# Hybrid layer: gated recurrence, rotary attention, gated merge, normalisation, feed-forward network

A Trainium2 kernel in Tile, and a series of changes to it. Each change is traced through the code, then its result is given.

The kernel runs one layer over 256 tokens, with each operand of the weight products split into a high and a low float32r part so that three partial products stand for one product. plan() fixes the order of 89 weight loads; stage() brings one into a raw tile and splits it on the scalar and vector engines into tiles of whi and wlo, four slots each (the two held blocks go to s8 slots instead), and fetch() pops the results from ready in that order. Some large products use seven quarter products instead of eight, with mixed weight blocks summed beforehand in DRAM by DMAs issued from gpsimd. Two PSUM pools, mm and aux, hold four banks each. Dependencies between tiles give the semaphores, and manual_schedule blocks fix the written order on the engines they name.

## The inputs

The reference program's inputs, by name, type and shape:

~~~text
x: float32 [1, 256, 1024]
w_in: float32 [1, 1024, 9216]
lb_logits: float32 [2, 1024]
hgrn_norm_w: float32 [1, 1024]
w_branch_a: float32 [1, 1024, 1024]
w_branch_b: float32 [1, 1024, 1024]
b_gate: float32 [1, 2048]
w_out: float32 [1, 1024, 1024]
ln1_w: float32 [1, 1024]
ln1_b: float32 [1, 1024]
w_ffn_in: float32 [1, 1024, 5632]
w_ffn_down: float32 [1, 2816, 1024]
ln2_w: float32 [1, 1024]
ln2_b: float32 [1, 1024]
~~~

## The kernel

This version passes the check below. Parts that the changes do not touch are left out, as marked.

~~~python
import math
from contextlib import ExitStack
import numpy as np
import concourse.bass as bass
import concourse.tile as tile
from concourse import mybir
from concourse._compat import with_exitstack
F32 = mybir.dt.float32
F32R = mybir.dt.float32r
U32 = mybir.dt.uint32
AF = mybir.ActivationFunctionType
ALU = mybir.AluOpType
PSUM = bass.MemoryType.PSUM
P = 128
T = 256
NT = T // P
D = 1024
KC = D // P
H = 8
FF = 2816
NF = FF // P
LEVELS = 7
ALPHA = 2.0 ** 0.25
LN_EPS = 1e-5
RMS_EPS = 1e-6
SCALE = P ** -0.5
NEG = -1e30
LOOKAHEAD = 3
GATES = (0, 1, 2, 3, )
PROJECTIONS = (0, 1, 2, 3, )
FIRST = ((768, 512), (768, 512), (1280,))
WARM = 10
EARLY = 4
HOLD_IN = 2
KQ = 8
KW = 16
PRODUCTS = (11, "u1", "u2", "u3", 22, "u4", 21)
GATE_PRODUCTS = (11, "u1", "u3", "u2", 21, 22, "u4")
GATES_BEHIND = (0, 2, 4, 5)
SUMS_WITH = (2, 3, 4, 5, 6, 7, 8, 10, 9, 11, 12, 13, 14, 15, 16, 26,
             38, 39, 40, 41, 56, 57, 58, 59, 60, 61, 62, 63, 64, 65, 66, 67)
SUMS = (("u3", 12), ("u1", 11), ("u2", 11), ("u3", 22, "add"), ("u1", 12, "add"), ("u4", 21),
        ("u2", "u3", "add"), ("u4", "u2", "add"))
C_COS = 0
C_SIN = C_COS + T
C_CAUSAL = C_SIN + T
C_MASK = C_CAUSAL + 3 * P
C_END = C_MASK + LEVELS * P
ORDER = np.concatenate([np.arange(P), np.arange(T - 1, P - 1, -1)])
def shape_constants():
    c = np.zeros((P, C_END), np.float32)
    i = np.arange(P)
    c[:, C_CAUSAL:C_CAUSAL + P] = np.where(i[None, :] <= i[:, None], 0.0, NEG)
    c[:, C_CAUSAL + 2 * P:C_MASK] = np.where(i[None, :] >= i[:, None], 0.0, NEG)
    half = P // 2
    inv = np.float32(10000.0) ** (-np.arange(half, dtype=np.float32) / np.float32(half))
    ang = np.arange(T, dtype=np.float32)[:, None] * inv.astype(np.float32)[None, :]
    cos = np.cos(ang.astype(np.float64)).astype(np.float32)[ORDER].T
    sin = np.sin(ang.astype(np.float64)).astype(np.float32)[ORDER].T
    c[:, C_COS:C_COS + T] = np.concatenate([cos, cos], 0)
    c[:, C_SIN:C_SIN + T] = np.concatenate([-sin, sin], 0)
    for l in range(LEVELS):
        n = 2 ** l
        b, r = i >> (l + 1), (i >> l) & 1
        m = (b[:, None, None, None] == np.arange(64 // n)[None, None, :, None]) & \
            (r[:, None, None, None] == np.arange(2)[None, :, None, None]) & np.ones((1, 1, 1, n), bool)
        c[:, C_MASK + l * P:C_MASK + (l + 1) * P] = m.reshape(P, P)
    return np.concatenate([np.eye(P, dtype=np.float32), c], 1)
def plan():
    blocks, steps = [], []
    def block(*key):
        if key not in blocks:
            blocks.append(key)
        return blocks.index(key)
    def add(w, k0, kn, c0, n, held=False):
        steps.append((block(w, k0, kn, c0 if isinstance(c0, tuple) else (c0,), n), kn, held))
    def quarter(w, k0, c0, b):
        if isinstance(b, str):
            return w, k0, c0, b
        i, j = divmod(b, 10)
        return block(w, k0 + (i - 1) * KQ // 2, KQ // 2, (c0 + (j - 1) * 512,), 512)
    def summed(*groups):
        return [(quarter(*g, op[0]), quarter(*g, op[1]), len(op) == 3) for op in SUMS for g in groups]
    def feat(w, c0, n):
        for c in range(c0, c0 + n, 256):
            add(w, 0, 8, c, 256)
    def tok(w, c0, n):
        for c in range(c0, c0 + n, 512):
            add(w, 0, 4, c, 512)
            add(w, 4, 4, c, 512)
    feat("w_in", 0, 1024)
    tok("w_in", 2048, 1024)
    feat("w_in", 8192, 1024)
    for n, b in enumerate(GATE_PRODUCTS):
        steps.append((quarter("w_in", 0, 3072, b), KQ // 2, False))
        if n in GATES_BEHIND:
            feat("w_in", 7168 + 256 * GATES_BEHIND.index(n), 256)
    for n, b in enumerate(GATE_PRODUCTS):
        steps.append((quarter("w_in", 0, 6144, b), KQ // 2, False))
        if n in GATES_BEHIND:
            i, c = divmod(GATES_BEHIND.index(n), 2)
            feat("w_in", 5120 - 1024 * i + 256 * c, 256)
    for c in range(512, 1024, 256):
        feat("w_in", 5120 + c, 256)
        feat("w_in", 4096 + c, 256)
    feat("w_branch_a", 0, 1024)
    feat("w_branch_b", 0, 1024)
    for k in range(0, KC, 2):
        add("w_out", k, 2, 0, 1024)
    for j in range(0, EARLY, 2):
        for k in range(0, KC, 4):
            add("w_ffn_in", k, 4, (j * P, FF + j * P), 256, j < HOLD_IN)
    for j in range(EARLY, NF, 2):
        add("w_ffn_in", 0, 8, j * P, 256)
        add("w_ffn_in", 0, 8, FF + j * P, 256)
    for b in PRODUCTS:
        for k in range(0, KW, KQ):
            steps.append((quarter("w_ffn_down", k, 0, b), KQ // 2, False))
    for k in range(KW, NF, 2):
        add("w_ffn_down", k, 2, 0, 1024)
    sums = summed(("w_in", 0, 3072)) + summed(("w_in", 0, 6144)) + summed(*(("w_ffn_down", k, 0) for k in range(0, KW, KQ)))
    return blocks, steps, sums
@with_exitstack
def hybrid_layer_kernel(ctx: ExitStack, tc, x, xw, vecs, wts, ln1_w, ln1_b, ln2_w, ln2_b, consts, out):
    nc = tc.nc
    pool = lambda name, bufs, **kw: ctx.enter_context(tc.tile_pool(name=name, bufs=bufs, **kw))
    cp = pool("cp", 1)
    wraw = pool("wraw", 3)
    whi = pool("whi", 4)
    wlo = pool("wlo", 4)
# ... lines 131 to 133 left out
    klp = scan.enter_context(tc.tile_pool(name="klp", bufs=1))
    hd2 = scan.enter_context(tc.tile_pool(name="hd2", bufs=2))
    mm = pool("mm", 4, space=PSUM)
    aux = pool("aux", 4, space=PSUM)
    def slot(name, dt=F32):
        return big.tile([P, 2048], dt, tag="s8", name=name)
    def r32(ap):
        return ap.bitcast(F32)
    class Pair:
        def __init__(self, name):
            self.parts = [slot(f"{name}{i}", F32R).rearrange("p (k u t) -> p k u t", k=KC // 2, u=2)
                          for i in range(2)]
        def __getitem__(self, key):
            u, ks, ts = key
            if isinstance(ks, int):
                i, ks = divmod(ks, KC // 2)
            else:
                i, k0 = divmod(ks.start, KC // 2)
                ks = slice(k0, k0 + ks.stop - ks.start)
            return self.parts[i][:, ks, u, ts]
        def both(self, k):
            i, k = divmod(k, KC // 2)
            return self.parts[i][:, k, :, :]
    class Part:
        def __init__(self, pair, u):
            self.pair, self.u = pair, u
        def __getitem__(self, key):
            return self.pair[self.u, key[1], key[2]]
    _, loads, sums = plan()
    mixed_weights = {}
    def source(at):
        if not isinstance(at, tuple):
            return wts[at]
        if at not in mixed_weights:
            mixed_weights[at] = tc.dram_tile([P, 2048], F32, name=f"{at[3]}_{at[2]}_{at[1]}")
        return mixed_weights[at]
    ready = []
    state = {"next": 0}
    def split(dst_h, dst_l, src):
        nc.scalar.copy(dst_h, src)
        nc.vector.tensor_sub(dst_l, src, r32(dst_h))
    def ks_of(pieces):
        at = np.cumsum((0,) + tuple(pieces))
        return [slice(int(a), int(b)) for a, b in zip(at[:-1], at[1:])]
    def stage(pieces=None, eng=nc.vector):
        i = state["next"]
        if i >= len(loads):
            return
        state["next"] += 1
        at, k, held = loads[i]
        src = source(at).rearrange("p (k c) -> p k c", k=k)
        view = lambda z: z.rearrange("p (k c) -> p k c", k=k)
        home, tag = (late, "late") if state.get("four") and i % 4 == 0 else (wraw, "raw")
        raw = view(home.tile([P, 2048], F32, tag=tag, name=f"raw{i}"))
        if held:
            h, l = view(slot(f"wh{i}", F32R)), view(slot(f"wl{i}", F32R))
        else:
            h = view(whi.tile([P, 2048], F32R, tag="h", name=f"wh{i}"))
            l = view(wlo.tile([P, 2048], F32R, tag="l", name=f"wl{i}"))
        for ks in ks_of(pieces or (k,)):
            load = nc.sync.dma_start(raw[:, ks, :], src[:, ks, :])
            if i < EARLY:
                tc.keep_in_program_order(load)
            nc.scalar.copy(h[:, ks, :], raw[:, ks, :])
            yield
            eng.tensor_sub(l[:, ks, :], raw[:, ks, :], r32(h[:, ks, :]))
            yield
        ready.append((h, l))
        for _ in range(SUMS_WITH.count(i)):
            sum_weights(r32(l[:, 0, 0:1]))
    mark = cp.tile([P, 1], F32, tag="mark", name="mark")
    ticks = cp.tile([P, len(sums)], F32, tag="ticks", name="ticks")
    def sum_weights(behind):
        n = len(SUMS_WITH) - len(sums)
        dst, src, add = sums.pop(0)
        tick = ticks[:, n:n + 1]
        nc.vector.tensor_copy(tick, behind)
        tc.keep_in_program_order(nc.gpsimd.tensor_tensor(mark, tick, tick, op=ALU.add))
        more = dict(accum_op=ALU.add, max_dma_last_dim=2048) if add else {}
        tc.keep_in_program_order(nc.gpsimd.dma_start(source(dst), source(src), **more))
    def fetch(ahead=LOOKAHEAD):
        while state["next"] < len(loads) and len(ready) < 1 + ahead:
            list(stage())
        return ready.pop(0)
    def prefetch(n):
        for _ in range(n):
            list(stage())
    xTr = slot("xTr").rearrange("p (k t) -> p k t", k=KC)
    xP = Pair("xP")
    xTh, xTl = Part(xP, 0), Part(xP, 1)
    vec = cp.tile([P, 5 * H], F32, tag="vec", name="vec")
    ident = cp.tile([P, P], F32, tag="ident", name="ident")
    cst = klp.tile([P, C_END], F32, tag="cst", name="cst")
# ... lines 227 to 230 left out
    ones = klp.tile([P, P], F32R, tag="ones", name="ones")
    half = cp.tile([P, 4], F32, tag="half", name="half")
    nw = vec[:, 16:24]
    bg = vec[:, 24:40]
    lb = cp.tile([P, 2 * H], F32, tag="lb", name="lb")
    def lower_bounds():
        lbm = cp.tile([P, 4 * H], F32, tag="lbm", name="lbm")
        nc.vector.tensor_max(lbm[:, 0:H], vec[:, 0:H], vec[:, H:2 * H])
        nc.vector.tensor_sub(lbm[:, H:2 * H], vec[:, 0:H], lbm[:, 0:H])
        nc.vector.tensor_sub(lbm[:, 2 * H:3 * H], vec[:, H:2 * H], lbm[:, 0:H])
        lbe = cp.tile([P, 4 * H], F32, tag="lbe", name="lbe")
        nc.scalar.activation(lbe[:, 0:2 * H], lbm[:, H:3 * H], AF.Exp)
        nc.vector.tensor_add(lbe[:, 2 * H:3 * H], lbe[:, 0:H], lbe[:, H:2 * H])
        nc.vector.reciprocal(lbe[:, 3 * H:4 * H], lbe[:, 2 * H:3 * H])
        nc.vector.tensor_mul(lb[:, 0:H], lbe[:, 0:H], lbe[:, 3 * H:4 * H])
        nc.vector.tensor_scalar(lb[:, H:2 * H], lb[:, 0:H], -1.0, 1.0, op0=ALU.mult, op1=ALU.add)
    def feat_pair(name, ah=None, al=None, p=mm):
        ah, al = (xTh, xTl) if ah is None else (ah, al)
        wh, wl = fetch()
        ps = p.tile([P, 2, T], F32, tag="mm" if p is mm else "aux", name=name)
        for f in range(2):
            feat_steps(ps[:, f, :], wh, wl, f, ah, al, range(KC))
        return ps
    def wide_pair(name, p, tag, a, ahead=LOOKAHEAD):
        wh, wl = fetch(ahead)
        pss = []
        for f in range(2):
            ps = p.tile([P, 2, T], F32, tag=tag, name=f"{name}{f}")
            wcol = slice(f * P, (f + 1) * P)
            for k in range(KC):
                nc.tensor.matmul(ps, wh[:, k, wcol], a.both(k), start=(k == 0), stop=False)
                nc.tensor.matmul(ps[:, 0, :], wl[:, k, wcol], a[0, k, slice(0, T)],
                                 start=False, stop=(k == KC - 1))
            pss.append(ps)
        return pss
    def wide_sum(pss, dst):
        for f, z in enumerate(pss):
            nc.scalar.copy(dst[f], z[:, 1, :])
            nc.vector.tensor_add(dst[f], z[:, 0, :], dst[f])
    def block_product(ps, lh, ll, wh, wl, first=True, last=True):
        for k in range(KQ // 2):
            go = dict(skip_group_check=not (first and last))
            nc.tensor.matmul(ps, lh[:, k, :], wh[:, k, :], start=first and k == 0, stop=False, **go)
            nc.tensor.matmul(ps, lh[:, k, :], wl[:, k, :], start=False, stop=False, **go)
            nc.tensor.matmul(ps, ll[:, k, :], wh[:, k, :], start=False, stop=k == KQ // 2 - 1, **go)
    def differences(a, s, h, l):
        for i, (n, m) in enumerate(((a(1, 0), a(1, 4)), (a(0, 0), a(1, 0)))):
            nc.vector.tensor_sub(s[:, i], n, m)
        split(h[:, 0:2], l[:, 0:2], s)
        yield
        nc.vector.tensor_sub(s[:, 0], a(0, 0), s[:, 0])
        nc.vector.tensor_sub(s[:, 1], a(0, 4), s[:, 0])
        split(h[:, 2:4], l[:, 2:4], s)
        yield
    mixed4 = lambda z: z.rearrange("p (i k t) -> p i k t", i=4, k=KQ // 2)
    def feat_steps(ps, wh, wl, f, ah, al, ks, k0=0):
        wcol = slice(f * P, (f + 1) * P)
        for k in ks:
            kk = k0 + k
            nc.tensor.matmul(ps, wh[:, k, wcol], ah[:, kk, :], start=(kk == 0), stop=False)
            nc.tensor.matmul(ps, wh[:, k, wcol], al[:, kk, :], start=False, stop=False)
            nc.tensor.matmul(ps, wl[:, k, wcol], ah[:, kk, :], start=False, stop=(kk == KC - 1))
    def first_k(k, pieces):
        raw = slot(f"first{k}")
        if k % 2 == 0:
            first[:] = [p.tile([P, 2048], F32R, tag=t, name=f"w{t}f{k}") for p, t in ((whi, "h"), (wlo, "l"))]
        h, l = [z[:, k % 2 * D:(k % 2 + 1) * D] for z in first]
        at = 0
        for n, c in enumerate(pieces):
            tc.keep_in_program_order(nc.sync.dma_start(raw[:, at:at + c], xw[:, k, at:at + c]))
            if n == 0:
                split(xTh[:, k, :], xTl[:, k, :], raw[:, 0:T])
            cs = slice(max(at, T) - T, at + c - T)
            split(h[:, cs], l[:, cs], raw[:, T + cs.start:T + cs.stop])
            at += c
        nc.gpsimd.tensor_copy(xTr[:, k, :], raw[:, 0:T])
        return h, l
    first = []
    def feat_first(pss, k, wh, wl):
        for f0 in range(0, H, 4):
            for f in range(f0, f0 + 4):
                wcol = slice(f * P, (f + 1) * P)
                nc.tensor.matmul(pss[f], wh[:, wcol], xTh[:, k, :], start=(k == 0), stop=False)
                nc.tensor.matmul(pss[f], wh[:, wcol], xTl[:, k, :], start=False, stop=False)
                if k > 2:
                    nc.tensor.matmul(pss[f], wl[:, wcol], xTh[:, k, :], start=False, stop=(k == KC - 1))
            for f in range(f0, f0 + 4 if k < 3 else f0):
                wcol = slice(f * P, (f + 1) * P)
                nc.tensor.matmul(pss[f], wl[:, wcol], xTh[:, k, :], start=False, stop=False)
    def tok_chunk(name, evac):
        pss = [mm.tile([P, 512], F32, tag="mm", name=f"{name}_{t}") for t in range(NT)]
# ... lines 322 to 336 left out
    def forget(h, ps):
        nc.scalar.activation(Kt[:, :, h, :], by_half(ps), AF.Sigmoid, scale=-1.0)
        nc.scalar.activation(Fg[:, :, h, :], by_half(ps), AF.Sigmoid)
        nc.vector.tensor_scalar(Fg[:, :, h, :], Fg[:, :, h, :], lb[:, H + h:H + h + 1], lb[:, h:h + 1],
                                op0=ALU.mult, op1=ALU.add)
    ET = mybir.EngineType
    with tc.manual_schedule(engines={ET.PE, ET.DVE, ET.Activation}):
        act = cp.tile([P, 2], F32, tag="act", name="act")
# ... lines 345 to 347 left out
        warm = aux.tile([P, P], F32, tag="aux", name="warm")
# ... lines 349 to 352 left out
        hf = [p.tile([P, T], F32, tag=t, name=f"hf{f}") for f, (p, t) in enumerate([(mm, "mm")] * 4 + [(aux, "aux")] * 4)]
# ... lines 354 to 361 left out
    for j in range(4):
# ... lines 363 to 366 left out
        sg = hd2.tile([P, 2, T], F32, tag="sg", bufs=3, name=f"sgq{j}")
# ... lines 368 to 379 left out
    def free_view(ap, offset, dims):
        return bass.AP(ap.tensor, ap.offset + offset, [ap.ap[0]] + dims)
    def earlier(z, n, h0=0, nh=H):
        return free_view(z, h0 * P, [[H * P + n, NT], [P, nh], [2 * n, 64 // n], [1, n]])
    def later(z, n, h0=0, nh=H):
        return free_view(z, h0 * P + n, [[H * P - n, NT], [P, nh], [2 * n, 64 // n], [1, n]])
    def fold(dst, src, tmp):
        lo, hi = slice(0, P // 2), slice(P // 2, P)
        nc.scalar.copy(tmp[lo], src[hi])
        nc.vector.tensor_add(src[lo], src[lo], tmp[lo])
        nc.scalar.copy(dst[lo], src[lo])
        nc.vector.tensor_sub(dst[hi], src[lo], r32(dst[lo]))
    def hgrn_steps():
# ... lines 393 to 398 left out
        for g in range(4):
            ps = aux.tile([P, 4, P], F32, tag="aux", name=f"sd{g}")
# ... lines 401 to 409 left out
        for l in range(LEVELS):
            n = 2 ** l
            nb = 64 // n
            KL = klp.tile([P, H, P], F32, tag="kl", name=f"kl{l}")
# ... lines 414 to 420 left out
            for g in range(2):
                ps = aux.tile([P, 4, P], F32, tag="aux", name=f"sc{l}_{g}")
# ... lines 423 to 444 left out
        SL = klp.tile([P, H, P], F32, tag="kl", name="SL")
        for g in range(2):
            ps = aux.tile([P, 4, P], F32, tag="aux", name=f"sc7_{g}")
# ... lines 448 to 454 left out
        for g in range(2):
            for u in range(NT):
                ps = aux.tile([P, 4, P], F32, tag="aux", name=f"o{g}{u}")
# ... lines 458 to 463 left out
                sq = hd2.tile([P, 4, P], F32, tag="sg", bufs=3, name=f"sq{g}{u}")
                st = sm.tile([P, 12], F32, tag="ost", name=f"ost{g}{u}")
# ... lines 466 to 474 left out
            for j in range(2):
                h0 = 4 * g + 2 * j
                pt = aux.tile([P, 2, T], F32, tag="aux", name=f"ot{g}{j}")
# ... lines 478 to 481 left out
                for a in range(2):
# ... lines 483 to 486 left out
                    nc.vector.scalar_tensor_tensor(yl, pt[:, a, :], nw[:, h:h + 1], r32(yh),
                                                   op0=ALU.mult, op1=ALU.subtract)
        yield
    class Steps:
        def __init__(self):
            self.gens = []
        def step(self, n=1):
            for _ in range(n):
                while self.gens:
                    try:
                        next(self.gens[0])
                        break
                    except StopIteration:
                        self.gens.pop(0)
        def drain(self):
            while self.gens:
                self.step()
    side = Steps()
    yah, yal, yP = [], [], []
    side.gens.append(hgrn_steps())
    side.step()
    for c in range(2):
        for _ in tok_chunk(f"hi{c}", lambda t, ps: nc.scalar.copy(hv[:, t, c * 512:(c + 1) * 512], ps)):
            pass
        side.step((1, 0)[c])
    hgs = slot("hgs").rearrange("p (t d) -> p t d", t=NT)
    lo, hi = slice(0, 512), slice(512, D)
    def quad_stage(name, ah, al, sh, sl, dst, final):
        plain = lambda t, k: (ah[:, k:k + KQ // 2, t * P:(t + 1) * P], al[:, k:k + KQ // 2, t * P:(t + 1) * P])
        mixed = lambda i: (sh[:, i], sl[:, i])
        b = [mm.tile([P, 512], F32, tag="mm", name=f"{name}{i}") for i in range(4)]
        p = hd2.tile([P, 512], F32, tag="sg", bufs=3, name=f"{name}p")
        block_product(b[0], *plain(0, 0), *fetch())
        nc.scalar.copy(p, b[0])
        yield
        block_product(b[1], *mixed(0), *fetch())
        nc.vector.tensor_sub(dst[:, 0, hi], b[1], p)
        block_product(b[2], *mixed(1), *fetch())
        nc.scalar.copy(dst[:, 1, hi], b[2])
        yield
        block_product(b[3], *mixed(2), *fetch())
        nc.vector.tensor_sub(dst[:, 1, lo], p, b[3])
        nc.vector.tensor_sub(dst[:, 1, hi], b[3], dst[:, 1, hi])
        block_product(b[0], *plain(0, 4), *fetch(), first=False)
        final(dst[:, 0, lo], b[0])
        nc.vector.tensor_add(dst[:, 1, hi], dst[:, 1, hi], dst[:, 0, hi])
        final(dst[:, 1, hi])
        yield
        block_product(b[3], *mixed(3), *fetch(), first=False)
        nc.vector.tensor_add(dst[:, 0, hi], dst[:, 0, hi], b[3])
        final(dst[:, 0, hi])
        yield
        block_product(b[2], *plain(1, 4), *fetch(), first=False)
        nc.vector.tensor_add(dst[:, 1, lo], dst[:, 1, lo], b[2])
        final(dst[:, 1, lo])
    def plain_copy(z, src=None):
        if src is not None:
            nc.scalar.copy(z, src)
    def gate_pair(g, name, b0, j, p=mm):
        cs = range(2 * j, 2 * j + 2)
        if g is gb or j in GATES:
            wide_sum(wide_pair(f"{name}{j}", p, "mm" if p is mm else "aux", xP), [g[:, c, :] for c in cs])
            ps = g[:, 2 * j:2 * j + 2, :]
        else:
            ps = feat_pair(f"{name}{j}", p=p)
        for f, c in enumerate(cs):
            nc.scalar.activation(g[:, c, :], ps[:, f, :], AF.Sigmoid, bias=bg[:, b0 + c:b0 + c + 1])
# ... lines 554 to 572 left out
    def rope_pair(nm, dst, j, p=mm):
# ... lines 574 to 576 left out
        tmp = hd2.tile([P, 2, T], F32, tag="sg", bufs=3, name=f"rt{nm}{j}")
# ... lines 578 to 587 left out
    def spared(i):
        if not spares:
            spares.append(klp.tile([P, 2, 3 * P], F32, tag="kl", name="ms"))
        return spares[0][:, i, :]
    def moba_head(h):
        ps = mm.tile([P, 3 * P], F32, tag="mm", name=f"s{h}")
        nc.tensor.matmul(ps[:, 0:P], qT[:, h, 0:P], kT[:, h, 0:P], start=True, stop=True)
        nc.tensor.matmul(ps[:, P:3 * P], qT[:, h, P:T], kT[:, h, :], start=True, stop=True)
        s = hd2.tile([P, 3 * P], F32, tag="ms", name=f"ms{h}") if h % 4 < 2 else spared(h % 4 - 2)
        st = sm.tile([P, 8], F32, tag="st", bufs=4, name=f"st{h}")
# ... lines 598 to 607 left out
        pt = aux.tile([P, 3 * P], F32, tag="aux", name=f"pt{h}")
        for b in range(3):
            nc.tensor.transpose(pt[:, b * P:(b + 1) * P], p[:, b * P:(b + 1) * P], ident)
        pT = hd2.tile([P, P], F32, tag="pT", name=f"pT{h}")
        both = hd2.tile([P, 2, T], F32R, tag="sg", bufs=3, name=f"pTp{h}")
# ... lines 613 to 616 left out
        po = aux.tile([P, T], F32, tag="aux", name=f"po{h}")
# ... lines 618 to 623 left out
    def moba_heads():
        heads = [moba_head(h) for h in range(H)]
        next(heads[0])
        for i in range(H):
            if i < H - 1:
                next(heads[i + 1])
            next(heads[i])
            yield
# ... lines 632 to 645 left out
    for j in range(4):
        side.step()
        cs = slice(2 * j, 2 * j + 2)
        if j in PROJECTIONS:
            z = hd2.tile([P, 2, T], F32, tag="sg", bufs=3, name=f"za{j}s")
# ... lines 651 to 655 left out
    scan.close()
    late = pool("late", 1)
    gate = pool("gate", 1)
    mTh = slot("mTh", F32R).rearrange("p (k t) -> p k t", k=KC)
    mTl = slot("mTl", F32R).rearrange("p (k t) -> p k t", k=KC)
    kept = gate.tile([P, 2, 512], F32, tag="kept", name="kept")
    def zb_pair(j, ordered):
        z = kept[:, j % 2, :].rearrange("p (f t) -> p f t", f=2)
        more = stage() if ordered else iter(())
        wide_sum(wide_pair(f"zb{j}", mm, "mm", yb, 0 if ordered else LOOKAHEAD), [z[:, f, :] for f in range(2)])
        next(more, None)
        cs = slice(2 * j, 2 * j + 2)
        nc.vector.tensor_mul(gb[:, cs, :], z, gb[:, cs, :])
        nc.vector.tensor_add(ga[:, cs, :], ga[:, cs, :], gb[:, cs, :])
        next(more, None)
        split(mTh[:, cs, :], mTl[:, cs, :], ga[:, cs, :])
        list(more)
    for j in range(1):
        zb_pair(j, False)
    def bcast(name, w, b):
        t = slot(name).rearrange("p (a d) -> p a d", a=2)
        nc.gpsimd.dma_start(t[:, 0, :], w[0].partition_broadcast(P))
        nc.gpsimd.dma_start(t[:, 1, :], b[0].partition_broadcast(P))
        return t
    def rows_pass(parts, lhs, t, tiles, ktot, onto=False):
        ts = slice(t * P, (t + 1) * P)
        lh, ll = lhs
        for ps, n0 in parts:
            ns = slice(n0, n0 + ps.shape[1])
            for k0, wh, wl in tiles:
                for k in range(2):
                    kk = k0 + k
                    go = dict(skip_group_check=onto)
                    nc.tensor.matmul(ps, lh(kk)[:, ts], wh[:, k, ns], start=(kk == 0), stop=False, **go)
                    nc.tensor.matmul(ps, lh(kk)[:, ts], wl[:, k, ns], start=False, stop=False, **go)
                    nc.tensor.matmul(ps, ll(kk)[:, ts], wh[:, k, ns], start=False, stop=(kk == ktot - 1), **go)
    def layer_norm(name, t, parts, res, wb, r, store=None, made=()):
        stats = sm.tile([P, len(parts), 6], F32, tag="bst", name=f"{name}s{t}")
        for i, (ps, n0) in enumerate(parts):
            ns = slice(n0, n0 + ps.shape[1])
            if n0 // 512 in made:
                nc.vector.tensor_add(r[:, ns], r[:, ns], ps)
            else:
                nc.vector.scalar_tensor_tensor(r[:, ns], res[:, ns], ALPHA, ps, op0=ALU.mult, op1=ALU.add)
            nc.vector.bn_stats(stats[:, i, :], r[:, ns])
        ag = sm.tile([P, 4], F32, tag="bag", name=f"{name}a{t}")
        nc.vector.bn_aggr(ag[:, 0:2], stats)
        nc.vector.tensor_scalar(ag[:, 2:3], ag[:, 1:2], LN_EPS, None, op0=ALU.add)
        nc.gpsimd.tensor_tensor(ag[:, 3:4], ag[:, 2:3], half[:, 0:1], op=ALU.pow)
        halves = [slice(0, 512), slice(512, D)]
        for ns in halves:
            nc.vector.scalar_tensor_tensor(r[:, ns], r[:, ns], ag[:, 0:1], wb[:, 0, ns],
                                           op0=ALU.subtract, op1=ALU.mult)
        for ns in halves:
            nc.vector.scalar_tensor_tensor(r[:, ns], r[:, ns], ag[:, 3:4], wb[:, 1, ns],
                                           op0=ALU.mult, op1=ALU.add)
            if store is not None:
                nc.sync.dma_start(store[:, ns], r[:, ns])
    def row_parts(name, widths, n0=0):
        parts = []
        for i, (p, w) in enumerate(widths):
            parts.append((p.tile([P, w], F32, tag="aux" if p is aux else "mm", name=f"{name}{i}"), n0))
            n0 += w
        return parts
    xr = slot("xr").rearrange("p (t d) -> p t d", t=NT)
    nc.gpsimd.dma_start(xr, x.rearrange("(t p) d -> p t d", p=P))
    wb1 = bcast("wb1", ln1_w, ln1_b)
    x1 = slot("x1").rearrange("p (t d) -> p t d", t=NT)
    x1p = Pair("x1p")
    ah, al = [], []
    def more_a():
        i = len(ah)
        ah.append(slot(f"ah{i}", F32R).rearrange("p (k t) -> p k t", k=KC))
        al.append(slot(f"al{i}", F32R).rearrange("p (k t) -> p k t", k=KC))
    more_a()
    araw = [slot("araw0").rearrange("p (k t) -> p k t", k=KC)]
    def norm1(t):
        layer_norm("n1", t, pss[t], xr[:, t, :], wb1, x1[:, t, :])
    def norm1_transpose(t):
        ts = slice(t * P, (t + 1) * P)
        for g in range(2):
            ps = mm.tile([P, 4, P], F32, tag="mm", name=f"x1t{t}{g}")
            for a in range(4):
                k = 4 * g + a
                nc.tensor.transpose(ps[:, a, :], x1[:, t, k * P:(k + 1) * P], ident)
            ks = slice(4 * g, 4 * g + 4)
            split(x1p[0, ks, ts], x1p[1, ks, ts], ps)
    class FfnEarly:
        def __init__(self, t, j, first, second):
            self.t, self.j, self.w = t, j, (first, second)
            self.ts = slice(t * P, (t + 1) * P)
            self.ps = mm.tile([P, 2, 256], F32, tag="mm", name=f"fe{j}{t}")
        def product(self, q):
            (wh, wl), ps, ts = self.w[q], self.ps, self.ts
            for k in range(4):
                kk = 4 * q + k
                nc.tensor.matmul(ps, x1p[0, kk, ts], wh[:, k, :], start=(kk == 0), stop=False)
                nc.tensor.matmul(ps, x1p[1, kk, ts], wh[:, k, :], start=False, stop=False)
                nc.tensor.matmul(ps, x1p[0, kk, ts], wl[:, k, :], start=False, stop=(kk == KC - 1))
        def silu(self):
            self.sg = gate.tile([P, 256], F32, tag=f"sg{self.j % 4}", name=f"se{self.j}{self.t}")
            nc.scalar.activation(self.sg, self.ps[:, 0, :], AF.Silu)
            nc.vector.tensor_mul(self.sg, self.sg, self.ps[:, 1, :])
        def transpose(self):
            pt = aux.tile([P, 2, P], F32, tag="aux", name=f"fet{self.j}{self.t}")
            for a in range(2):
                nc.tensor.transpose(pt[:, a, :], self.sg[:, a * P:(a + 1) * P], ident)
            js = slice(self.j, self.j + 2)
            nc.scalar.copy(araw[0][:, js, self.ts], pt)
            if self.t == 0:
                split(ah[0][:, js, self.ts], al[0][:, js, self.ts], pt)
# ... lines 767 to 806 left out
    def mixed_a(n):
        if n == 0:
            spare.extend(unit(slot(f"s{x}", F32R)) for x in "hl")
            spare.append(unit(gate.tile([P, 2048], F32R, tag="sb", name="sb")))
# ... lines 811 to 822 left out
    def difference(n, m, part):
        if m == 0:
            return (ah, al)[part][n][:, 0:KQ // 2, P:T]
        if n == 0:
            return spare[part][:, m]
        return spare[part][:, 0] if m == 1 else spare[2][:, 2 * part + m - 2]
    state["four"] = True
    room = slot("room").rearrange("p (i f t) -> p i f t", i=4, f=2)
    for j in range(EARLY, NF, 2):
        n = j // 2 % 2
        both = []
        if j in (KQ, KW):
            mixing = mixed_a(j // KQ - 1)
        for i, (nm, p, tag) in enumerate([("g", mm, "mm"), ("u", aux, "aux")]):
            pss = wide_pair(f"f{nm}{j}", p, tag, x1p)
            s = room[:, 2 * i + n, :, :]
            for f, ps in enumerate(pss):
                nc.scalar.copy(s[:, f, :], ps[:, 1, :])
                nc.vector.tensor_add(s[:, f, :], ps[:, 0, :], s[:, f, :])
            if i == 0:
                nc.scalar.activation(s, s, AF.Silu)
            both.append(s)
            if j in (KQ, KW):
                next(mixing)
        i, k = divmod(j, KC)
        if i == len(ah):
            more_a()
        if j == KQ:
            araw.append(slot("araw1").rearrange("p (k t) -> p k t", k=KC))
        a = araw[i][:, k:k + 2, :] if j < KW else both[0]
        nc.vector.tensor_mul(a, both[0], both[1])
        ts = slice(0, P) if j < KW and k < KQ // 2 else slice(0, T)
        split(ah[i][:, k:k + 2, ts], al[i][:, k:k + 2, ts], a[:, :, ts])
    pss = [row_parts("wd0", [(aux, 512)] * 2), row_parts("wd1", [(aux, 512), (aux, 256), (mm, 256)])]
    lhs = (lambda kk: ah[kk // KC][:, kk % KC, :], lambda kk: al[kk // KC][:, kk % KC, :])
    def quad_product(n, parts, n0=0):
        go = dict(skip_group_check=n > 4)
        for i in range(KW // KQ):
            wh, wl = fetch()
            plain = lambda t, k: [z[i][:, k:k + KQ // 2, t * P:(t + 1) * P] for z in (ah, al)]
            mixed = lambda m: [difference(i, m, part) for part in range(2)]
            lh, ll = (plain(0, 0), mixed(0), mixed(2), mixed(1), mixed(3), plain(1, 4), plain(0, 4))[n]
            for ps, p0 in parts:
                ns = slice(p0 - n0, p0 - n0 + ps.shape[1])
                for k in range(KQ // 2):
                    end = n < 5 and i == KW // KQ - 1 and k == KQ // 2 - 1
                    nc.tensor.matmul(ps, lh[:, k, :], wh[:, k, ns], start=n < 5 and i + k == 0, stop=False, **go)
                    nc.tensor.matmul(ps, lh[:, k, :], wl[:, k, ns], start=False, stop=False, **go)
                    nc.tensor.matmul(ps, ll[:, k, :], wh[:, k, ns], start=False, stop=end, **go)
    lo, hi = slice(0, 512), slice(512, D)
    wb2 = bcast("wb2", ln2_w, ln2_b)
    p, f, g = kept[:, 0, :], kept[:, 1, :], room[:, 0, :, :].rearrange("p f t -> p (f t)")
    quad_product(0, pss[0][:1])
    nc.scalar.copy(p, pss[0][0][0])
    quad_product(1, pss[1][1:], 512)
    for ps, p0 in pss[1][1:]:
        nc.scalar.copy(f[:, p0 - 512:p0 - 512 + ps.shape[1]], ps)
    px = mm.tile([P, 512], F32, tag="mm", name="px")
    quad_product(2, [(px, 0)])
    nc.vector.tensor_sub(p, p, px)
    quad_product(3, pss[1][:1])
    nc.scalar.copy(g, pss[1][0][0])
    quad_product(4, pss[0][1:], 512)
    quad_product(5, pss[1][:1])
    quad_product(6, pss[0][:1])
    nc.vector.tensor_sub(f, f, p)
    nc.vector.tensor_add(g, g, p)
    for t, ns, piece, op in ((0, hi, f, ALU.add), (1, lo, p, ALU.add), (1, hi, g, ALU.subtract)):
        nc.vector.scalar_tensor_tensor(x1[:, t, ns], x1[:, t, ns], ALPHA, piece, op0=ALU.mult, op1=op)
    tiles = []
    for k in range(KW, NF, 2):
        tiles.append((k,) + fetch())
        rows_pass(pss[0], lhs, 0, tiles[-1:], NF, True)
    layer_norm("n2", 0, pss[0], x1[:, 0, :], wb2, x1[:, 0, :], store=out[0:P, :], made=(1,))
    with tc.manual_schedule(engines={ET.PE}):
        rows_pass(pss[1], lhs, 1, tiles, NF, True)
    with tc.manual_schedule(engines={ET.DVE}):
        layer_norm("n2", 1, pss[1], x1[:, 1, :], wb2, x1[:, 1, :], store=out[P:T, :], made=(0, 1))
_INS = ['x', 'xw', 'vecs', 'wts', 'ln1_w', 'ln1_b', 'ln2_w', 'ln2_b', 'consts']
def kernel(**inputs):
    import concourse.bacc as _bacc
    from concourse.bass_utils import run_bass_kernel_spmd as _run
    given = {name: np.asarray(a) for name, a in inputs.items()}
    x = given['x'][0][ORDER]
    given['x'] = x
    given['xw'] = np.concatenate([x.T, given['w_in'][0][:, D:2 * D]], 1).reshape(KC, P, -1).transpose(1, 0, 2)
    given['vecs'] = np.concatenate([given[n].reshape(-1, P) for n in ('lb_logits', 'hgrn_norm_w', 'b_gate')]).T
    given['consts'] = shape_constants()
    given['wts'] = np.stack([
        np.concatenate([given[w][0][k0 * P:(k0 + kn) * P, c:c + n] for c in c0], 1)
        .reshape(kn, P, -1).transpose(1, 0, 2).reshape(P, -1)
        for w, k0, kn, c0, n in plan()[0]])
    nc = _bacc.Bacc("TRN2", target_bir_lowering=False, num_devices=1)
    arrays, args = {}, []
    for name in _INS:
        a = np.ascontiguousarray(given[name])
        arrays[f"in_{name}_dram"] = a
        args.append(nc.dram_tensor(f"in_{name}_dram", a.shape, mybir.dt.from_np(a.dtype), kind="ExternalInput").ap())
    args.append(nc.dram_tensor("out_0_dram", (T, D), F32, kind="ExternalOutput").ap())
    with tile.TileContext(nc, schedule_with_timeline_sim=True) as tc:
        hybrid_layer_kernel(tc, *args)
    r = _run(nc, [arrays], core_ids=[0])
    got = np.empty((1, T, D), np.float32)
    got[0, ORDER] = r.results[0]["out_0_dram"]
    return got
~~~

## The check

Each version is built for the chip and then run in the instruction-level simulator with its race detector on. The run must end, and the outputs must be finite and agree with the reference within bounds. A version can fail by a data race (a PSUM bank conflict among them), a semaphore race, a deadlock, NaN or inf, wrong values, a read of memory that it has not written, or a refusal by the build. The simulator fills memory that was never written with NaN and refuses most reads of bytes that still belong to an earlier tile. Tile gives a tile its slot at its first write; tiles of one tag take their slots in the order in which the code first writes them, while other ready work may be reordered; a deadlock over slots is found when the kernel is built.

## Change 1, to the kernel above

~~~diff
--- before.py
+++ after.py
@@ -869,6 +869,8 @@
                     nc.tensor.matmul(ps, lh[:, k, :], wh[:, k, ns], start=n < 5 and i + k == 0, stop=False, **go)
                     nc.tensor.matmul(ps, lh[:, k, :], wl[:, k, ns], start=False, stop=False, **go)
                     nc.tensor.matmul(ps, ll[:, k, :], wh[:, k, ns], start=False, stop=end, **go)
+            if i == 0:
+                list(stage())
     lo, hi = slice(0, 512), slice(512, D)
     wb2 = bcast("wb2", ln2_w, ln2_b)
     p, f, g = kept[:, 0, :], kept[:, 1, :], room[:, 0, :, :].rearrange("p f t -> p (f t)")
~~~

The change makes quad_product stage one more weight block after the matmuls of its first half. Two things are to be checked: whether each whi and wlo tile written by the extra stage() takes a slot whose last reader comes before it, and whether fetch() still hands out the blocks in the order of the plan, with every mixed block summed before its load.

`fetch()` with `LOOKAHEAD = 3` fills `ready` to four and pops one, so the feed-forward loop leaves loads 72, 73 and 74 there. `quad_product(0, pss[0][:1])` stages 75 and pops 72. After the matmuls on 72, `list(stage())` stages 76. whi and wlo have four slots each, so 76 joins 73, 74 and 75 in the slots of 72, whose last readers are the matmuls just written. The second `fetch()` finds four entries, stages nothing and pops 73. Each later half repeats this: block i + 4 takes the slots of block i, after the matmuls of block i.

`ready` is appended in load order and popped from the front. Loads 72 to 85 therefore serve the seven products and 86 to 88 the row tiles; the last extra call stages 88. In `SUMS_WITH` the last sum goes with load 67, while the first mixed block of the down projection is load 74. The sums write `tc.dram_tile` tiles, and the load of such a tile waits for its writers, so every mixed block is complete when read.

Verdict: it passes the check.

Result: the version passed the check.

## Change 2, on top of change 1

~~~diff
--- before.py
+++ after.py
@@ -37,10 +37,11 @@
 PRODUCTS = (11, "u1", "u2", "u3", 22, "u4", 21)
 GATE_PRODUCTS = (11, "u1", "u3", "u2", 21, 22, "u4")
 GATES_BEHIND = (0, 2, 4, 5)
-SUMS_WITH = (2, 3, 4, 5, 6, 7, 8, 10, 9, 11, 12, 13, 14, 15, 16, 26,
+DOWN_ORDER = (0, 1, 3, 4, "a", 2, 6, "b", "c", 5)
+SUMS_WITH = (2, 3, 4, 5, 6, 7, 8, 9, 10, 11, 12, 13, 14, 15, 23, 26,
              38, 39, 40, 41, 56, 57, 58, 59, 60, 61, 62, 63, 64, 65, 66, 67)
-SUMS = (("u3", 12), ("u1", 11), ("u2", 11), ("u3", 22, "add"), ("u1", 12, "add"), ("u4", 21),
-        ("u2", "u3", "add"), ("u4", "u2", "add"))
+SUMS = (("u3", 12), ("u1", 11), ("u2", 11), ("u3", 22, "add"), ("u1", 12, "add"),
+        ("u2", "u3", "add"), ("u4", 21), ("u4", "u2", "add"))
 C_COS = 0
 C_SIN = C_COS + T
 C_CAUSAL = C_SIN + T
@@ -113,11 +114,12 @@
     for j in range(EARLY, NF, 2):
         add("w_ffn_in", 0, 8, j * P, 256)
         add("w_ffn_in", 0, 8, FF + j * P, 256)
-    for b in PRODUCTS:
+    for n in DOWN_ORDER:
+        if isinstance(n, str):
+            add("w_ffn_down", KW + 2 * "abc".index(n), 2, 0, 1024)
+            continue
         for k in range(0, KW, KQ):
-            steps.append((quarter("w_ffn_down", k, 0, b), KQ // 2, False))
-    for k in range(KW, NF, 2):
-        add("w_ffn_down", k, 2, 0, 1024)
+            steps.append((quarter("w_ffn_down", k, 0, PRODUCTS[n]), KQ // 2, False))
     sums = summed(("w_in", 0, 3072)) + summed(("w_in", 0, 6144)) + summed(*(("w_ffn_down", k, 0) for k in range(0, KW, KQ)))
     return blocks, steps, sums
 @with_exitstack
@@ -858,7 +860,7 @@
     def quad_product(n, parts, n0=0):
         go = dict(skip_group_check=n > 4)
         for i in range(KW // KQ):
-            wh, wl = fetch()
+            wh, wl = fetch(0)
             plain = lambda t, k: [z[i][:, k:k + KQ // 2, t * P:(t + 1) * P] for z in (ah, al)]
             mixed = lambda m: [difference(i, m, part) for part in range(2)]
             lh, ll = (plain(0, 0), mixed(0), mixed(2), mixed(1), mixed(3), plain(1, 4), plain(0, 4))[n]
@@ -874,31 +876,56 @@
     lo, hi = slice(0, 512), slice(512, D)
     wb2 = bcast("wb2", ln2_w, ln2_b)
     p, f, g = kept[:, 0, :], kept[:, 1, :], room[:, 0, :, :].rearrange("p f t -> p (f t)")
-    quad_product(0, pss[0][:1])
-    nc.scalar.copy(p, pss[0][0][0])
-    quad_product(1, pss[1][1:], 512)
-    for ps, p0 in pss[1][1:]:
-        nc.scalar.copy(f[:, p0 - 512:p0 - 512 + ps.shape[1]], ps)
-    px = mm.tile([P, 512], F32, tag="mm", name="px")
-    quad_product(2, [(px, 0)])
-    nc.vector.tensor_sub(p, p, px)
-    quad_product(3, pss[1][:1])
-    nc.scalar.copy(g, pss[1][0][0])
-    quad_product(4, pss[0][1:], 512)
-    quad_product(5, pss[1][:1])
-    quad_product(6, pss[0][:1])
-    nc.vector.tensor_sub(f, f, p)
-    nc.vector.tensor_add(g, g, p)
-    for t, ns, piece, op in ((0, hi, f, ALU.add), (1, lo, p, ALU.add), (1, hi, g, ALU.subtract)):
-        nc.vector.scalar_tensor_tensor(x1[:, t, ns], x1[:, t, ns], ALPHA, piece, op0=ALU.mult, op1=op)
-    tiles = []
-    for k in range(KW, NF, 2):
-        tiles.append((k,) + fetch())
-        rows_pass(pss[0], lhs, 0, tiles[-1:], NF, True)
-    layer_norm("n2", 0, pss[0], x1[:, 0, :], wb2, x1[:, 0, :], store=out[0:P, :], made=(1,))
-    with tc.manual_schedule(engines={ET.PE}):
-        rows_pass(pss[1], lhs, 1, tiles, NF, True)
-    with tc.manual_schedule(engines={ET.DVE}):
+    def product(n):
+        if n == 0:
+            quad_product(0, pss[0][:1])
+            nc.scalar.copy(p, pss[0][0][0])
+        elif n == 1:
+            quad_product(1, pss[1][1:], 512)
+            for ps, p0 in pss[1][1:]:
+                nc.scalar.copy(f[:, p0 - 512:p0 - 512 + ps.shape[1]], ps)
+        elif n == 2:
+            px = mm.tile([P, 512], F32, tag="mm", name="px")
+            quad_product(2, [(px, 0)])
+            nc.vector.tensor_sub(p, p, px)
+            nc.vector.tensor_sub(f, f, p)
+            nc.vector.tensor_add(g, g, p)
+            pieces.extend(((0, hi, f, ALU.add), (1, lo, p, ALU.add), (1, hi, g, ALU.subtract)))
+        elif n == 3:
+            quad_product(3, pss[1][:1])
+            nc.scalar.copy(g, pss[1][0][0])
+        elif n == 4:
+            quad_product(4, pss[0][1:], 512)
+        elif n == 5:
+            quad_product(5, pss[1][:1])
+        else:
+            quad_product(6, pss[0][:1])
+    pieces = []
+    def residual():
+        if pieces:
+            t, ns, piece, op = pieces.pop(0)
+            nc.vector.scalar_tensor_tensor(x1[:, t, ns], x1[:, t, ns], ALPHA, piece, op0=ALU.mult, op1=op)
+    with tc.manual_schedule(engines={ET.PE, ET.DVE, ET.Activation}):
+        tiles = []
+        for n in DOWN_ORDER:
+            if not isinstance(n, str):
+                product(n)
+                prefetch(1)
+                if n != 2:
+                    residual()
+                continue
+            tiles.append((KW + 2 * "abc".index(n),) + fetch(0))
+            rows_pass(pss[0], lhs, 0, tiles[-1:], NF, True)
+            if n == "a":
+                prefetch(1)
+                rows_pass(pss[1], lhs, 1, tiles[-1:], NF, True)
+            else:
+                prefetch(1)
+                residual()
+                if n == "c":
+                    residual()
+                    layer_norm("n2", 0, pss[0], x1[:, 0, :], wb2, x1[:, 0, :], store=out[0:P, :], made=(1,))
+        rows_pass(pss[1], lhs, 1, tiles[1:], NF, True)
         layer_norm("n2", 1, pss[1], x1[:, 1, :], wb2, x1[:, 1, :], store=out[P:T, :], made=(0, 1))
 _INS = ['x', 'xw', 'vecs', 'wts', 'ln1_w', 'ln1_b', 'ln2_w', 'ln2_b', 'consts']
 def kernel(**inputs):
~~~

The change reorders the down-projection products and sums, interleaves the last three row tiles, fetches without lookahead, and schedules PE, DVE and Activation manually. Two things are to be checked: whether every whi and wlo slot that stage() reuses has its last reader earlier in the written order, and whether each block in mixed_weights receives all its sums before it is loaded or read by another sum.

The block starts with loads 72 to 74 in `ready`, and each pop is paired with one stage, so four h and four l tiles are live. Row tile "a" pops 80, and its `prefetch(1)` stages 83 into the slots of 79, last read in product 4. Load 84 takes the slots of 80 after the first half of product 2, behind `rows_pass(pss[1], lhs, 1, tiles[-1:], NF, True)`. At "b", 88 takes the slots of 84, read in product 6. Loads 85 to 88 then fill the four slots, nothing further is staged, and `tiles[1:]` can still read 85 and 86. Every slot wait points backwards in the written order.

In the new `SUMS`, u3 gets 12 and 22 before `("u2", "u3", "add")`, and that precedes `("u4", "u2", "add")`. The first gate group ends with load 9 and first loads a mixed block at 14. In the second, u1, u3, u2 and u4 finish with 14, 13, 15 and 26 and load at 25, 26, 28 and 33. The down sums end with 67, before load 74. Dependencies on the DRAM tiles make each reader wait.

Verdict: it passes the check.

Result: the version passed the check.

## Change 3, on top of change 2

~~~diff
--- before.py
+++ after.py
@@ -39,7 +39,7 @@
 GATES_BEHIND = (0, 2, 4, 5)
 DOWN_ORDER = (0, 1, 3, 4, "a", 2, 6, "b", "c", 5)
 SUMS_WITH = (2, 3, 4, 5, 6, 7, 8, 9, 10, 11, 12, 13, 14, 15, 23, 26,
-             38, 39, 40, 41, 56, 57, 58, 59, 60, 61, 62, 63, 64, 65, 66, 67)
+             38, 39, 40, 41, 56, 57, 58, 59, 60, 61, 62, 63)
 SUMS = (("u3", 12), ("u1", 11), ("u2", 11), ("u3", 22, "add"), ("u1", 12, "add"),
         ("u2", "u3", "add"), ("u4", 21), ("u4", "u2", "add"))
 C_COS = 0
@@ -80,8 +80,8 @@
             return w, k0, c0, b
         i, j = divmod(b, 10)
         return block(w, k0 + (i - 1) * KQ // 2, KQ // 2, (c0 + (j - 1) * 512,), 512)
-    def summed(*groups):
-        return [(quarter(*g, op[0]), quarter(*g, op[1]), len(op) == 3) for op in SUMS for g in groups]
+    def summed(*groups, ops=SUMS):
+        return [(quarter(*g, op[0]), quarter(*g, op[1]), len(op) == 3) for op in ops for g in groups]
     def feat(w, c0, n):
         for c in range(c0, c0 + n, 256):
             add(w, 0, 8, c, 256)
@@ -119,8 +119,9 @@
             add("w_ffn_down", KW + 2 * "abc".index(n), 2, 0, 1024)
             continue
         for k in range(0, KW, KQ):
-            steps.append((quarter("w_ffn_down", k, 0, PRODUCTS[n]), KQ // 2, False))
-    sums = summed(("w_in", 0, 3072)) + summed(("w_in", 0, 6144)) + summed(*(("w_ffn_down", k, 0) for k in range(0, KW, KQ)))
+            b = PRODUCTS[n]
+            steps.append((quarter("w_ffn_down", k, 0, "u2" if b == "u4" else b), KQ // 2, {21: ("keep", k), "u4": ("onto", k)}.get(b, False)))
+    sums = summed(("w_in", 0, 3072)) + summed(("w_in", 0, 6144)) + summed(*(("w_ffn_down", k, 0) for k in range(0, KW, KQ)), ops=SUMS[:-2])
     return blocks, steps, sums
 @with_exitstack
 def hybrid_layer_kernel(ctx: ExitStack, tc, x, xw, vecs, wts, ln1_w, ln1_b, ln2_w, ln2_b, consts, out):
@@ -185,15 +186,26 @@
         at, k, held = loads[i]
         src = source(at).rearrange("p (k c) -> p k c", k=k)
         view = lambda z: z.rearrange("p (k c) -> p k c", k=k)
-        home, tag = (late, "late") if state.get("four") and i % 4 == 0 else (wraw, "raw")
-        raw = view(home.tile([P, 2048], F32, tag=tag, name=f"raw{i}"))
-        if held:
+        place = held if isinstance(held, tuple) else (None, None)
+        home, tag = (late, "late") if state.get("four") and i % 4 == 0 or place == ("keep", 0) else (wraw, "raw")
+        if place[0] == "onto":
+            raw = state.pop(place)
+        elif place == ("keep", KQ):
+            raw = view(slot(f"raw{i}"))
+        else:
+            raw = view(home.tile([P, 2048], F32, tag=tag, name=f"raw{i}"))
+        if place[0] == "keep":
+            state["onto", place[1]] = raw
+        if held is True:
             h, l = view(slot(f"wh{i}", F32R)), view(slot(f"wl{i}", F32R))
         else:
             h = view(whi.tile([P, 2048], F32R, tag="h", name=f"wh{i}"))
             l = view(wlo.tile([P, 2048], F32R, tag="l", name=f"wl{i}"))
         for ks in ks_of(pieces or (k,)):
-            load = nc.sync.dma_start(raw[:, ks, :], src[:, ks, :])
+            if place[0] == "onto":
+                load = nc.gpsimd.dma_start(raw[:, ks, :], src[:, ks, :], accum_op=ALU.add, max_dma_last_dim=2048)
+            else:
+                load = nc.sync.dma_start(raw[:, ks, :], src[:, ks, :])
             if i < EARLY:
                 tc.keep_in_program_order(load)
             nc.scalar.copy(h[:, ks, :], raw[:, ks, :])
@@ -890,7 +902,6 @@
             nc.vector.tensor_sub(p, p, px)
             nc.vector.tensor_sub(f, f, p)
             nc.vector.tensor_add(g, g, p)
-            pieces.extend(((0, hi, f, ALU.add), (1, lo, p, ALU.add), (1, hi, g, ALU.subtract)))
         elif n == 3:
             quad_product(3, pss[1][:1])
             nc.scalar.copy(g, pss[1][0][0])
@@ -900,19 +911,14 @@
             quad_product(5, pss[1][:1])
         else:
             quad_product(6, pss[0][:1])
-    pieces = []
-    def residual():
-        if pieces:
-            t, ns, piece, op = pieces.pop(0)
-            nc.vector.scalar_tensor_tensor(x1[:, t, ns], x1[:, t, ns], ALPHA, piece, op0=ALU.mult, op1=op)
+            for t, ns, piece, op in ((0, hi, f, ALU.add), (1, lo, p, ALU.add), (1, hi, g, ALU.subtract)):
+                nc.vector.scalar_tensor_tensor(x1[:, t, ns], x1[:, t, ns], ALPHA, piece, op0=ALU.mult, op1=op)
     with tc.manual_schedule(engines={ET.PE, ET.DVE, ET.Activation}):
         tiles = []
         for n in DOWN_ORDER:
             if not isinstance(n, str):
                 product(n)
                 prefetch(1)
-                if n != 2:
-                    residual()
                 continue
             tiles.append((KW + 2 * "abc".index(n),) + fetch(0))
             rows_pass(pss[0], lhs, 0, tiles[-1:], NF, True)
@@ -921,9 +927,7 @@
                 rows_pass(pss[1], lhs, 1, tiles[-1:], NF, True)
             else:
                 prefetch(1)
-                residual()
                 if n == "c":
-                    residual()
                     layer_norm("n2", 0, pss[0], x1[:, 0, :], wb2, x1[:, 0, :], store=out[0:P, :], made=(1,))
         rows_pass(pss[1], lhs, 1, tiles[1:], NF, True)
         layer_norm("n2", 1, pss[1], x1[:, 1, :], wb2, x1[:, 1, :], store=out[P:T, :], made=(0, 1))
~~~

The change drops the u4 sums of the down projection in DRAM, keeps the raw tiles of quarter 21, and adds u2 onto them by an accumulating load. Two things are to be checked: whether the late and s8 slots can hold the kept tiles until that load, and whether the accumulation follows all earlier reads of the tile and finds u2 complete.

Loads 83 and 84 carry `("keep", k)`, and 87 and 88 carry `("onto", k)`. The single late slot serves load 80, whose copy and subtract end its use, and then 83. Load 84 takes `raw = view(slot(f"raw{i}"))`, and 88 reuses a kept tile, so no later load asks for late. In s8, both tiles of `x1p` are last read at j = 20; afterwards only `wb2` and the tile of load 84 claim slots, two claims against two freed slots. Both kept tiles can stay.

The copy and subtract of 83 and 84 are written before the load with `accum_op=ALU.add`. That load writes the same tile, so it waits for them and for the first fill. It is issued from gpsimd, the queue that the Trainium skill's "DMA: Bandwidth & Descriptors" requires for accumulation. `SUMS[:-2]` ends with `("u2", "u3", "add")`, placed with loads 62 and 63, and the DRAM tile makes 87 and 88 wait for it. The raw tile becomes quarter 21 plus u2, which is u4. The residual pieces follow product 2 and precede both norms.

Verdict: it passes the check.

Result: the version passed the check.

## Change 4, on top of change 2

~~~diff
--- before.py
+++ after.py
@@ -37,9 +37,9 @@
 PRODUCTS = (11, "u1", "u2", "u3", 22, "u4", 21)
 GATE_PRODUCTS = (11, "u1", "u3", "u2", 21, 22, "u4")
 GATES_BEHIND = (0, 2, 4, 5)
-DOWN_ORDER = (0, 1, 3, 4, "a", 2, 6, "b", "c", 5)
+DOWN_ORDER = (0, 1, 3, 4, 6, "a", 2, "b", "c", 5)
 SUMS_WITH = (2, 3, 4, 5, 6, 7, 8, 9, 10, 11, 12, 13, 14, 15, 23, 26,
-             38, 39, 40, 41, 56, 57, 58, 59, 60, 61, 62, 63, 64, 65, 66, 67)
+             38, 39, 40, 41, 56, 57, 58, 59, 60, 61, 62, 63)
 SUMS = (("u3", 12), ("u1", 11), ("u2", 11), ("u3", 22, "add"), ("u1", 12, "add"),
         ("u2", "u3", "add"), ("u4", 21), ("u4", "u2", "add"))
 C_COS = 0
@@ -80,8 +80,8 @@
             return w, k0, c0, b
         i, j = divmod(b, 10)
         return block(w, k0 + (i - 1) * KQ // 2, KQ // 2, (c0 + (j - 1) * 512,), 512)
-    def summed(*groups):
-        return [(quarter(*g, op[0]), quarter(*g, op[1]), len(op) == 3) for op in SUMS for g in groups]
+    def summed(*groups, ops=SUMS):
+        return [(quarter(*g, op[0]), quarter(*g, op[1]), len(op) == 3) for op in ops for g in groups]
     def feat(w, c0, n):
         for c in range(c0, c0 + n, 256):
             add(w, 0, 8, c, 256)
@@ -119,8 +119,9 @@
             add("w_ffn_down", KW + 2 * "abc".index(n), 2, 0, 1024)
             continue
         for k in range(0, KW, KQ):
-            steps.append((quarter("w_ffn_down", k, 0, PRODUCTS[n]), KQ // 2, False))
-    sums = summed(("w_in", 0, 3072)) + summed(("w_in", 0, 6144)) + summed(*(("w_ffn_down", k, 0) for k in range(0, KW, KQ)))
+            b = PRODUCTS[n]
+            steps.append((quarter("w_ffn_down", k, 0, "u2" if b == "u4" else b), KQ // 2, {21: ("keep", k), "u4": ("onto", k)}.get(b, False)))
+    sums = summed(("w_in", 0, 3072)) + summed(("w_in", 0, 6144)) + summed(*(("w_ffn_down", k, 0) for k in range(0, KW, KQ)), ops=SUMS[:-2])
     return blocks, steps, sums
 @with_exitstack
 def hybrid_layer_kernel(ctx: ExitStack, tc, x, xw, vecs, wts, ln1_w, ln1_b, ln2_w, ln2_b, consts, out):
@@ -185,9 +186,17 @@
         at, k, held = loads[i]
         src = source(at).rearrange("p (k c) -> p k c", k=k)
         view = lambda z: z.rearrange("p (k c) -> p k c", k=k)
-        home, tag = (late, "late") if state.get("four") and i % 4 == 0 else (wraw, "raw")
-        raw = view(home.tile([P, 2048], F32, tag=tag, name=f"raw{i}"))
-        if held:
+        place = held if isinstance(held, tuple) else (None, None)
+        home, tag = (late, "late") if state.get("four") and i % 4 == 0 or place == ("keep", 0) else (wraw, "raw")
+        if place[0] == "onto":
+            raw = state.pop(place)
+        elif place == ("keep", KQ):
+            raw = view(slot(f"raw{i}"))
+        else:
+            raw = view(home.tile([P, 2048], F32, tag=tag, name=f"raw{i}"))
+        if place[0] == "keep":
+            state["onto", place[1]] = raw
+        if held is True:
             h, l = view(slot(f"wh{i}", F32R)), view(slot(f"wl{i}", F32R))
         else:
             h = view(whi.tile([P, 2048], F32R, tag="h", name=f"wh{i}"))
@@ -890,7 +899,8 @@
             nc.vector.tensor_sub(p, p, px)
             nc.vector.tensor_sub(f, f, p)
             nc.vector.tensor_add(g, g, p)
-            pieces.extend(((0, hi, f, ALU.add), (1, lo, p, ALU.add), (1, hi, g, ALU.subtract)))
+            for t, ns, piece, op in ((0, hi, f, ALU.add), (1, lo, p, ALU.add), (1, hi, g, ALU.subtract)):
+                nc.vector.scalar_tensor_tensor(x1[:, t, ns], x1[:, t, ns], ALPHA, piece, op0=ALU.mult, op1=op)
         elif n == 3:
             quad_product(3, pss[1][:1])
             nc.scalar.copy(g, pss[1][0][0])
@@ -900,19 +910,12 @@
             quad_product(5, pss[1][:1])
         else:
             quad_product(6, pss[0][:1])
-    pieces = []
-    def residual():
-        if pieces:
-            t, ns, piece, op = pieces.pop(0)
-            nc.vector.scalar_tensor_tensor(x1[:, t, ns], x1[:, t, ns], ALPHA, piece, op0=ALU.mult, op1=op)
     with tc.manual_schedule(engines={ET.PE, ET.DVE, ET.Activation}):
         tiles = []
         for n in DOWN_ORDER:
             if not isinstance(n, str):
                 product(n)
                 prefetch(1)
-                if n != 2:
-                    residual()
                 continue
             tiles.append((KW + 2 * "abc".index(n),) + fetch(0))
             rows_pass(pss[0], lhs, 0, tiles[-1:], NF, True)
@@ -921,9 +924,7 @@
                 rows_pass(pss[1], lhs, 1, tiles[-1:], NF, True)
             else:
                 prefetch(1)
-                residual()
                 if n == "c":
-                    residual()
                     layer_norm("n2", 0, pss[0], x1[:, 0, :], wb2, x1[:, 0, :], store=out[0:P, :], made=(1,))
         rows_pass(pss[1], lhs, 1, tiles[1:], NF, True)
         layer_norm("n2", 1, pss[1], x1[:, 1, :], wb2, x1[:, 1, :], store=out[P:T, :], made=(0, 1))
~~~

The change drops the down projection's u4 sums in DRAM, moves product 6 forward, keeps the raw tiles of quarter 21, and loads u2 into them for the u4 step. Two things are to be checked: whether the raw tile holds quarter 21 plus u2 when it is split for product 5, and whether the late slot is free for each load that needs it.

For an `"onto"` step, `raw = state.pop(place)` returns the tile of quarter 21, and the load into it is `nc.sync.dma_start(raw[:, ks, :], src[:, ks, :])`, with no `accum_op`. It overwrites quarter 21 with u2, so product 5 would lack a term. That is a fault of values, visible only in a run.

The late pool has one slot. Under the new `DOWN_ORDER`, steps 80 and 81 are quarter 21, 82 is "a", 83 and 84 are u2, and 87 is the first `"onto"`. Load 80, `("keep", 0)`, takes the late slot, and its tile is used again by load 87. Load 84 has `i % 4 == 0` and needs late too. It is staged after product 6, while 87 is staged only after product 2.

Load 84 therefore waits for the slot until the copy and subtract of step 87 are done. On the manually ordered Activation engine, that copy stands behind the copy of step 84, which waits for load 84. The circle is closed, and it is found at the build, before any value is computed.

Verdict: it deadlocks.

Result: the version deadlocked.

~~~text
DeadlockException: Deadlock detected!
Tile raw84_4392 (needed by I-4395, InstDMACopy from kernel.py::205) is waiting for a slot of tag 'late' of pool 'late' (bufs=1); all of that tag's slots are held by raw80_4320.
If the tiles on a line above must be live at the same time, raise bufs= for their tag or give some of them another tag.
  line 952, in kernel: with tile.TileContext(nc, schedule_with_timeline_sim=True) as tc:
~~~

## Change 5, on top of change 2

~~~diff
--- before.py
+++ after.py
@@ -37,7 +37,7 @@
 PRODUCTS = (11, "u1", "u2", "u3", 22, "u4", 21)
 GATE_PRODUCTS = (11, "u1", "u3", "u2", 21, 22, "u4")
 GATES_BEHIND = (0, 2, 4, 5)
-DOWN_ORDER = (0, 1, 3, 4, "a", 2, 6, "b", "c", 5)
+DOWN_ORDER = (0, 1, 3, 4, 6, "a", 2, "b", "c", 5)
 SUMS_WITH = (2, 3, 4, 5, 6, 7, 8, 9, 10, 11, 12, 13, 14, 15, 23, 26,
              38, 39, 40, 41, 56, 57, 58, 59, 60, 61, 62, 63, 64, 65, 66, 67)
 SUMS = (("u3", 12), ("u1", 11), ("u2", 11), ("u3", 22, "add"), ("u1", 12, "add"),
@@ -185,9 +185,17 @@
         at, k, held = loads[i]
         src = source(at).rearrange("p (k c) -> p k c", k=k)
         view = lambda z: z.rearrange("p (k c) -> p k c", k=k)
-        home, tag = (late, "late") if state.get("four") and i % 4 == 0 else (wraw, "raw")
-        raw = view(home.tile([P, 2048], F32, tag=tag, name=f"raw{i}"))
-        if held:
+        place = held if isinstance(held, tuple) else (None, None)
+        home, tag = (late, "late") if state.get("four") and i % 4 == 0 or place == ("keep", 0) else (wraw, "raw")
+        if place[0] == "onto":
+            raw = state.pop(place)
+        elif place == ("keep", KQ):
+            raw = view(slot(f"raw{i}"))
+        else:
+            raw = view(home.tile([P, 2048], F32, tag=tag, name=f"raw{i}"))
+        if place[0] == "keep":
+            state["onto", place[1]] = raw
+        if held is True:
             h, l = view(slot(f"wh{i}", F32R)), view(slot(f"wl{i}", F32R))
         else:
             h = view(whi.tile([P, 2048], F32R, tag="h", name=f"wh{i}"))
@@ -890,7 +898,8 @@
             nc.vector.tensor_sub(p, p, px)
             nc.vector.tensor_sub(f, f, p)
             nc.vector.tensor_add(g, g, p)
-            pieces.extend(((0, hi, f, ALU.add), (1, lo, p, ALU.add), (1, hi, g, ALU.subtract)))
+            for t, ns, piece, op in ((0, hi, f, ALU.add), (1, lo, p, ALU.add), (1, hi, g, ALU.subtract)):
+                nc.vector.scalar_tensor_tensor(x1[:, t, ns], x1[:, t, ns], ALPHA, piece, op0=ALU.mult, op1=op)
         elif n == 3:
             quad_product(3, pss[1][:1])
             nc.scalar.copy(g, pss[1][0][0])
@@ -900,19 +909,12 @@
             quad_product(5, pss[1][:1])
         else:
             quad_product(6, pss[0][:1])
-    pieces = []
-    def residual():
-        if pieces:
-            t, ns, piece, op = pieces.pop(0)
-            nc.vector.scalar_tensor_tensor(x1[:, t, ns], x1[:, t, ns], ALPHA, piece, op0=ALU.mult, op1=op)
     with tc.manual_schedule(engines={ET.PE, ET.DVE, ET.Activation}):
         tiles = []
         for n in DOWN_ORDER:
             if not isinstance(n, str):
                 product(n)
                 prefetch(1)
-                if n != 2:
-                    residual()
                 continue
             tiles.append((KW + 2 * "abc".index(n),) + fetch(0))
             rows_pass(pss[0], lhs, 0, tiles[-1:], NF, True)
@@ -921,9 +923,7 @@
                 rows_pass(pss[1], lhs, 1, tiles[-1:], NF, True)
             else:
                 prefetch(1)
-                residual()
                 if n == "c":
-                    residual()
                     layer_norm("n2", 0, pss[0], x1[:, 0, :], wb2, x1[:, 0, :], store=out[0:P, :], made=(1,))
         rows_pass(pss[1], lhs, 1, tiles[1:], NF, True)
         layer_norm("n2", 1, pss[1], x1[:, 1, :], wb2, x1[:, 1, :], store=out[P:T, :], made=(0, 1))
~~~

The change moves product 6 ahead of row tile "a", applies all three residual pieces at the end of product 2, and adds keep and onto cases to stage(). Two things are to be checked: whether the held values from plan() still select the right tiles in stage(), and whether p, g and the PSUM parts are read and accumulated in a valid order under the new DOWN_ORDER.

The third field of every step from `plan()` is False or `j < HOLD_IN`, a bool. `isinstance(held, tuple)` is then false and `place` is `(None, None)`, so neither keep nor onto is taken. Late is still chosen by `state.get("four") and i % 4 == 0`, and `held is True` picks loads 50 and 51, as `if held` did. Loads 80, 84 and 88 use late in turn, each read only by its own copy and subtract, so one slot suffices.

Product 0 fills `p` by a copy written before product 6, which adds onto `pss[0][0]` without start. Products 0, 3, 1 and 4 open all five PSUM parts ahead of "a", so its passes add to started groups. `f` is copied after product 1 and `g` after product 3; product 2 then subtracts `px` from `p`, updates `f` and `g`, and applies the three pieces to x1. Both `layer_norm` calls come later, at "c" and at the end. `plan()` and the loop walk the same `DOWN_ORDER`, so each `fetch(0)` returns the block its product expects. Load 86 takes the h and l slots of 82 in product 2, behind both passes of "a".

Verdict: it passes the check.

Result: the version passed the check.

## Change 6, to the kernel above

~~~diff
--- before.py
+++ after.py
@@ -686,7 +686,7 @@
                 for k in range(2):
                     kk = k0 + k
                     go = dict(skip_group_check=onto)
-                    nc.tensor.matmul(ps, lh(kk)[:, ts], wh[:, k, ns], start=(kk == 0), stop=False, **go)
+                    nc.tensor.matmul(ps, lh(kk)[:, ts], wh[:, k, ns], start=(kk == first), stop=False, **go)
                     nc.tensor.matmul(ps, lh(kk)[:, ts], wl[:, k, ns], start=False, stop=False, **go)
                     nc.tensor.matmul(ps, ll(kk)[:, ts], wh[:, k, ns], start=False, stop=(kk == ktot - 1), **go)
     def layer_norm(name, t, parts, res, wb, r, store=None, made=()):
@@ -853,7 +853,7 @@
         nc.vector.tensor_mul(a, both[0], both[1])
         ts = slice(0, P) if j < KW and k < KQ // 2 else slice(0, T)
         split(ah[i][:, k:k + 2, ts], al[i][:, k:k + 2, ts], a[:, :, ts])
-    pss = [row_parts("wd0", [(aux, 512)] * 2), row_parts("wd1", [(aux, 512), (aux, 256), (mm, 256)])]
+    pss = [row_parts("wd0", [(aux, 512)] * 2), row_parts("wd1", [(aux, 512)] * 2)]
     lhs = (lambda kk: ah[kk // KC][:, kk % KC, :], lambda kk: al[kk // KC][:, kk % KC, :])
     def quad_product(n, parts, n0=0):
         go = dict(skip_group_check=n > 4)
~~~

The change makes rows_pass compare kk with first instead of 0 for its start flag, and gives wd1 two 512-column parts in aux. Two things are to be checked: whether first, as rows_pass sees it, sets start on the opening matmul of every group that needs it, and whether the four aux slots can hold all parts of wd0 and wd1 at once.

`rows_pass` has no parameter named `first`, so the name resolves to the enclosing `first = []`, the list that `first_k` fills with two tiles. `kk` is an integer, and comparing it with a list is always False, so `start` is never set. The printed down-projection calls begin at `kk` 16 and never needed it. The blocks of `add("w_out", k, 2, 0, 1024)`, in the form that `for k in range(2)` in `rows_pass` takes, do begin at `kk` 0, and `norm1` reads that product's PSUM parts.

The eight `hf` tiles already held all four mm and all four aux banks, and later tenants of aux include `pt` in `moba_head`, written by fp32 `nc.tensor.transpose`. By the Trainium skill's "PSUM — Partial Sum Buffer", such writes set the written bits, and a matmul without the start flag adds where a bit is set. The opening w_out matmul thus reads bytes still belonging to an earlier tile, which the simulator refuses; a chip would add stale values silently.

wd0 and wd1 now need four 512-column parts, exactly four aux slots of one bank each. That place holds, but the w_out product comes earlier.

Verdict: it reads memory that it has not written, or goes out of bounds.

Result: the version read memory that it had not written, or went out of bounds.

~~~text
RuntimeError: Attempt to read data for psum tensor wo00_2812 (id: 112) accessed memory that's potentially conflicting with
  - pt6_2618 (line 608, id: 102)
~~~
